# A change to a kernel

A Trainium2 kernel in raw Bass. Each change is traced through the code before it is run; then its result is given, and at the end why.

## The inputs

From the reference program:

~~~python
D_MODEL = 1024
BATCH = 1
SEQ = 512
DEPTH = 2
SSM_WIDTH = D_MODEL // 2
SSM_GROUP = 16
SSM_GROUPS = SSM_WIDTH // SSM_GROUP
SSM_STATE = 64
POOL_WIDTH = D_MODEL // 2
POOL_WINDOWS = (2, 4, 8, 16)
POOL_GROUP = POOL_WIDTH // len(POOL_WINDOWS)
HEAD_DIM = 64
N_HEADS = (D_MODEL // 2) // HEAD_DIM
N_KV_HEADS = 2
GQA_GROUP = N_HEADS // N_KV_HEADS
ATTN_WIDTH = N_HEADS * HEAD_DIM
KV_WIDTH = N_KV_HEADS * HEAD_DIM
BRANCH_WIDTH = D_MODEL // 2
N_BRANCH = 3
CMP_BLOCK = 32
CMP_STRIDE = 16
CMP_HIDDEN = 256
SEL_BLOCK = 64
SEL_TOP = 16
WINDOW = 512
Q_BLOCK = 64
ROPE_THETA = 10000.0
FF_HIDDEN = -(-8 * D_MODEL // (3 * 256)) * 256
DEEPNORM_ALPHA = (2 * DEPTH) ** 0.25
DEEPNORM_BETA = (8 * DEPTH) ** -0.25
LN_EPS = 1e-5
NEG = -1e30
IN_SIZES = (SSM_WIDTH, POOL_WIDTH, ATTN_WIDTH) + (KV_WIDTH,) * 6 + (3 * N_HEADS, N_BRANCH * D_MODEL)
IN_WIDTH = sum(IN_SIZES)
IN_OFFSETS = tuple(sum(IN_SIZES[:i + 1]) for i in range(len(IN_SIZES) - 1))
~~~

The reference program's inputs, by name, type and shape:

~~~text
x: float32 [1, 512, 1024]
positions: int32 [1, 512]
w_in: float32 [2, 1024, 5400]
ssm_a_re: float32 [2, 32, 64]
ssm_a_im: float32 [2, 32, 64]
ssm_log_dt: float32 [2, 32]
ssm_b_re: float32 [2, 32, 64, 16]
ssm_b_im: float32 [2, 32, 64, 16]
ssm_c_re: float32 [2, 32, 16, 64]
ssm_c_im: float32 [2, 32, 16, 64]
ssm_d: float32 [2, 512]
ssm_w_glu: float32 [2, 512, 1024]
pool_w: float32 [2, 4, 128, 128]
pool_scale: float32 [2, 512]
cmp_pos: float32 [2, 2, 32, 64]
cmp_w1: float32 [2, 2, 2048, 256]
cmp_b1: float32 [2, 2, 256]
cmp_w2: float32 [2, 2, 256, 64]
w_branch: float32 [2, 3, 512, 1024]
w_out: float32 [2, 1024, 1024]
ln_g: float32 [2, 2, 1024]
ln_b: float32 [2, 2, 1024]
ffn_w_in: float32 [2, 1024, 5632]
ffn_w_out: float32 [2, 2816, 1024]
~~~

## The kernel

This version passes the check below. Parts that the changes do not touch are left out, as marked.

~~~python
import math
from contextlib import ExitStack
import numpy as np
import concourse.bass as bass
from concourse import mybir
D, S, L, P = 1024, 512, 2, 128
KD = D // P
FF = 2816
KF = FF // P
HD, CH, NCMP, CSTR = 64, 256, 31, 16
NP = 32
SG, SC, SN = 32, 16, 64
# ... lines 13 to 24 left out
NQ = (KF - 2) // 2
NV = 7 * NQ
# ... lines 27 to 35 left out
OF = OO + NO
OG = OF + NF
NSLAB = OG + NG
NST = NSLAB - NV + 4 * NQ
QUADS = OF + 4
# ... lines 41 to 43 left out
FF_OUTS = NQ + 2
# ... lines 45 to 58 left out
def build_program(nc, wstream, w1s, smalls, norms, normrows, consts, xin, xtok, pos, out):
# ... lines 60 to 64 left out
    ADD, SUB, MUL, MAX, MIN = ALU.add, ALU.subtract, ALU.mult, ALU.max, ALU.min
# ... lines 66 to 70 left out
    def place(name, at, shape, dt=f32):
# ... lines 72 to 89 left out
    raw = own("raw", [P, 2, 1024])
# ... lines 91 to 131 left out
    at = big_at + 8192 + 10 * S
# ... lines 133 to 144 left out
    at = big_at + 17408
# ... lines 146 to 153 left out
    at = big_at + 4096
# ... lines 155 to 159 left out
    at = xf_at
# ... lines 161 to 165 left out
    at = big_at + 8192
# ... lines 167 to 179 left out
    at = ys_at
# ... lines 181 to 190 left out
    at = big_at + 12288
# ... lines 192 to 233 left out
    a11 = place("a11", big_at + 15360, [P, 1024])
    a21 = place("a21", ys_at + 2048, [P, 1024])
# ... lines 236 to 241 left out
    with ctx:
        ps = ctx.enter_context(nc.psum_tensor("ps", [P, 8, S], f32))
        def sem(name):
            return ctx.enter_context(nc.semaphore(name))
        raw_loaded = [sem("raw_loaded_even"), sem("raw_loaded_odd")]
        hi_ready, lo_ready, slab_done = sem("hi_ready"), sem("lo_ready"), sem("slab_done")
        act_out_freed, dve_out_freed = sem("act_out_freed"), sem("dve_out_freed")
        x_in = [sem("x_in_%d" % g) for g in range(4)]
        x_hi, x_ready = sem("x_hi"), sem("x_ready")
        consts_in, small_head_in, small_in = sem("consts_in"), sem("small_head_in"), sem("small_in")
        w1_in = [sem("w1_keys_in"), sem("w1_values_in")]
        rope_arg, rope_done = sem("rope_arg"), sem("rope_done")
        toep_zero = sem("toep_zero")
        qgate_psum, qgate_copied, qgate_tok, qgate_tanh = (sem(n) for n in ("qgate_psum", "qgate_copied", "qgate_tok", "qgate_tanh"))
        k_shifted, krot_done = [sem("k_rope_shifted"), sem("k_cmp_shifted")], sem("krot_done")
        vtok_psum, vtok_ready = sem("vtok_psum"), sem("vtok_ready")
        z_perm, z_ready = sem("z_perm"), sem("z_ready")
        z2_in = [sem("z2_keys_in"), sem("z2_values_in")]
        hid_tok, hid_copied, hid_psum, hid_biased, hid_ready = (
            sem(n) for n in ("hid_tok", "hid_copied", "hid_psum", "hid_biased", "hid_ready"))
        kc_psum, kc_ready = sem("kc_psum"), sem("kc_ready")
        masks_ready = sem("masks_ready")
        gelu_arg, gelu_tanh = sem("gelu_arg"), sem("gelu_tanh")
        dt_ready, angle_ready, sincos_ready = (sem(n) for n in ("dt_ready", "angle_ready", "sincos_ready"))
        lam_ready, eph_ready = (sem(n) for n in ("lam_ready", "eph_ready"))
        u_stored, u8_in = sem("u_stored"), [sem("u8_in_%d" % j) for j in range(4)]
        mats_even_ready, vt_psum, vt_ready, ka_psum, ka_copied, k_stored, k_zeroed = (
            sem(n) for n in ("mats_even_ready", "vt_psum", "vt_ready", "ka_psum", "ka_copied", "k_stored", "k_zeroed"))
        mats_ready = [mats_even_ready, sem("mats_odd_ready")]
        vmat_ready = sem("vmat_ready")
        toep_in = [sem("toep_in_even"), sem("toep_in_odd")]
        x_state_psum, x_state_taken, h_ready, y_psum, y8_ready, yt_psum, yfm_in = (sem(n) for n in ("x_state_psum", "x_state_taken", "h_ready", "y_psum", "y8_ready", "yt_psum", "yfm_in"))
        ygelu_ready, ys_hi, ys_ready = sem("ygelu_ready"), sem("ys_hi"), sem("ys_ready")
        qrot_psum, q_shifted, q_ready = sem("qrot_psum"), sem("q_shifted"), sem("q_ready")
        keys_split, keys_moved = sem("keys_split"), sem("keys_moved")
        cs_psum, cs_taken, cs_shift, cs_exp, cs_ready, cs_tpsum, cs_tready = (
            sem(n) for n in ("cs_psum", "cs_taken", "cs_shift", "cs_exp", "cs_ready", "cs_tpsum", "cs_tready"))
        s_psum, s_max, s_exp, s_ratio, p_first, p_second, s_tpsum, pt_first, pt_second, o_psum, o_hi, o_ready = (
            sem(n) for n in ("s_psum", "s_max", "s_exp", "s_ratio", "p_first", "p_second", "s_tpsum", "pt_first", "pt_second", "o_psum", "o_hi", "o_ready"))
        pool_ready, mix_psum, mix_hi_ready, mix_ready = sem("pool_ready"), sem("mix_psum"), sem("mix_hi_ready"), sem("mix_ready")
        glu_tanh, glu_raw, glu_hi, glu_ready = sem("glu_tanh"), sem("glu_raw"), sem("glu_hi"), sem("glu_ready")
        mg_tanh, mg_raw, mg_hi, mg_ready = sem("mg_tanh"), sem("mg_raw"), sem("mg_hi"), sem("mg_ready")
        t_psum, ln_var, ln_sd, ln_scalars, ln_first, ln_second, xt_psum, ln_x = (
# ... lines 285 to 291 stand in the diff
        rows_in, dressed, seeded = sem("rows_in"), sem("dressed"), sem("seeded")
        out_done = sem("out_done")
        block = ctx.enter_context(nc.Block())
        def tile_bank(fh, t):
            return 4 + t if fh == 0 else t
        def turned_bank(half, g):
            return (4, 5, 0, 1)[g] if half == 0 else (6, 7, 2, 3)[g]
        def f_bank(c):
            return (4, 5, 2, 3)[c]
        def quad_banks(q):
            return (6, 7, 4, 5) if q % 2 == 0 else (0, 1, 2, 3)
        def a22(q):
            return a_x[q % 2][:, :]
        def a12(q):
            return a_x[1 - q % 2][:, :]
        def quad_weights(q, v):
            return (a11[:, :], raw[:, 1, :], raw[:, 0, :], a12(q), a21[:, :], raw[:, 1, :], a22(q))[v]
        def quad_hi(w):
            return (wq_h[:, :], whi[:, 0, :], whi[:, 1, :])[w % 3]
        def quad_lo(w):
            return (wq_l[:, :], wlo[:, 0, :], wlo[:, 1, :])[w % 3]
        def quad_slab(l, q, v):
            return l * NSLAB + QUADS + 7 * q + v
        def first_half(buf, q):
            return buf[:, 2 * q + 2:2 * q + 4, 0:256]
        def second_half(buf, q):
            return buf[:, 2 * q + 2:2 * q + 4, 256:512]
        def two(x):
            return x.rearrange("p (f n) -> p f n", f=2)
        def token_view(buf, half, g):
            return buf[:, 2 * half:2 * half + 2, 2 * P * g:2 * P * g + 2 * P].rearrange("p t (m j) -> p m t j", j=P)
        def block_view(buf, half, g):
            return buf[:, 2 * g:2 * g + 2, 2 * P * half:2 * P * half + 2 * P].rearrange("p m (t j) -> p m t j", j=P)
        def b1_bank(i):
            return (0, 4, 0, 2, 4, 0, 2, 4, 0, 2, 0)[i]
        def unit_part(j, u):
            if j == 3 or u < 2:
                return u // 2, 4 * (u % 2), 4 * (u % 2) + 4
            return ((1, 0, 3), (1, 3, 6), (1, 6, 8), (2, 0, 2), (2, 2, 5), (2, 5, 8))[u - 2]
        def sbank(i):
            return 4 if i % 2 == 0 else 0
        def turned_at(i, kv):
            n = P * (i % 8 // 2 + 1)
            return (2, n * kv) if n <= S // 2 else (2 + kv, 0)
        def mix_bank(g):
            return (4, 5, 6, 4)[g]
        def first_slab(j):
            return OAT + 3 * j
        def att_bufs(j):
            return qraws[j % 2], qsh_b if j else qsh_a, pc_b if j else pc_a
        def smv(name, *shape):
            a, b = SM[name]
            v = sm[:, a:b]
            if len(shape) == 2:
                v = v.rearrange("p (a b) -> p a b", a=shape[0])
            return v
        def cnv(name):
            a, b = CN[name]
            return cn[:, a:b]
        def par_c(name, j):
            return smv(name, GP, SC)[:, 4 * j:4 * j + 4, :]
        def over(tab, q, n, j):
            return tab[:, q, 0:n, 4 * j:4 * j + 4].rearrange("p t g -> p g t").unsqueeze(3).to_broadcast([P, 4, n, SC])
        def taps(x, n):
            return x.unsqueeze(2).to_broadcast([P, 4, n, SC])
        v4 = "p (g t c) -> p g t c"
        def bc(ap, axis, n):
            v = ap.unsqueeze(axis)
            shape = list(v.shape)
            shape[axis] = n
            return v.to_broadcast(shape)
        @block.sync
        def _(sp):
            sp.dma_start(raw[:, 0, :], wstream[0, :, :]).then_inc(raw_loaded[0], 16)
            sp.wait_ge(x_hi, 2)
            sp.dma_start(raw[:, 1, :], wstream[1, :, :]).then_inc(raw_loaded[1], 16)
            def load_slab(n, s, skipped):
# ... lines 369 to 382 stand in the diff
                sp.dma_start(a21[:, :], wstream[at + 2, :, :]).then_inc(a21_in, 16)
                if q:
                    sp.wait_ge(lo_ready, quad_slab(l, q - 1, 6) + 3)
                else:
                    sp.wait_ge(t_sum, l * 4 + 4)
                sp.dma_start(a12(q), wstream[at + 1, :, :]).then_inc(a12_in, 16)
            def load_w1(l, m):
                j, part = m // 4, slice(1024 * (m % 4), 1024 * (m % 4) + 1024)
                sp.dma_start(w1[:, j, part], w1s[l * 2 + j, :, part]).then_inc(w1_in[j], 16)
            for l in range(L):
                for c in range(8):
                    load_slab(l * NSLAB + c, c % 2, l * (NSLAB - NST))
                    if c == 2 and l:
                        sp.wait_ge(ln_x, l * 16)
                    if c in (2, 3) and l:
                        for t in (2 * c - 4, 2 * c - 3):
                            sp.dma_start(scr_x[:, t, :], xt[:, t, :]).then_inc(x_stored, 16)
                    if c == 3:
                        sp.wait_ge(slab_done, l * NSLAB + 4)
                    if c in (3, 4, 5, 6):
                        load_w1(l, 2 * c - 6)
                        load_w1(l, 2 * c - 5)
                with sp.Fori(0, (OF + 2 - 8) // 2) as h:
                    for s in range(2):
                        load_slab(l * NSLAB + 8 + h * 2 + s, s, l * (NSLAB - NST))
# ... lines 408 to 414 stand in the diff
                with sp.Fori(0, NG // 2 - (l == L - 1)) as h:
                    for s in range(2):
                        load_slab(l * NSLAB + OG + h * 2 + s, s, (l + 1) * (NSLAB - NST))
            for g in range(4):
                if g % 2 == 0:
                    sp.wait_ge(ln_x, (2 * L - 1) * 8 + g // 2 + 1)
                else:
                    sp.wait_ge(x_ready, 2 * L * 8 + g // 2 + 1)
                cols = slice(2 * P * g, 2 * P * g + 2 * P)
                sp.dma_start(out[:, 0:2, cols], xt[:, 0:2, cols]).then_inc(out_done, 16)
            for t in (2, 3):
                sp.wait_ge(ln_x, (2 * L - 1) * 8 + t + 1)
                sp.dma_start(out[:, t, 0:S], xt[:, t, 0:S]).then_inc(out_done, 16)
                sp.wait_ge(x_ready, 2 * L * 8 + t + 1)
                sp.dma_start(out[:, t, S:], xt[:, t, S:]).then_inc(out_done, 16)
            sp.wait_ge(out_done, 128)
        @block.gpsimd
        def _(pool):
            def wait(signal, value):
                pool.drain()
                pool.wait_ge(signal, value)
                pool.tensor_tensor(carry[:, 0:1], carry[:, 1:2], carry[:, 1:2], ADD)
            head = 3 * GP
            def load_head(l):
                pool.dma_start(sm[:, 0:head], smalls[l, :, 0:head]).then_inc(small_head_in, 16)
            def load_small(l):
                pool.dma_start(sm[:, head:NSM], smalls[l, :, head:NSM]).then_inc(small_in, 16)
            load_head(0)
            pool.memset(toep[:, :, :], 0.0).then_inc(toep_zero, 1)
            pool.memset(carry[:, :], 0.0).then_inc(toep_zero, 1)
            pool.wait_ge(toep_zero, 2)
            wait(x_in[3], 16)
            pool.dma_start(cn[:, :], consts).then_inc(consts_in, 16)
            pool.dma_start(kro[:, 0, :].bitcast(i32), pos.partition_broadcast(P)).then_inc(consts_in, 16)
            pool.dma_start(nrm[:, :, :], norms).then_inc(consts_in, 16)
            load_small(0)
            for j in range(4):
                pool.dma_start(scr_k[j, :, :, 0:P], toep[0:SC, :, :]).then_inc(k_zeroed, 16)
            def tt(o, a, b, op):
                return pool.tensor_tensor(o, a, b, op)
            def cmul(orr, oi, ar, ai, br, bi, t1, t2):
# ... lines 456 to 458 left out
                tt(orr, t1, t2, SUB)
# ... lines 460 to 464 left out
            for l in range(L):
                if l:
                    wait(mix_ready, l * 4 + 1)
                    load_head(l)
                    load_small(l)
                wait(sincos_ready, l + 1)
# ... lines 471 to 475 left out
                    lo, n = slice(1, w + 1), slice(w + 1, 2 * w + 1)
                    pr, pi = bc(php[:, 0, w, :], 1, w), bc(php[:, 1, w, :], 1, w)
                    cmul(php[:, 0, n, :], php[:, 1, n, :], php[:, 0, lo, :], php[:, 1, lo, :], pr, pi, lam[:, 0, lo, :], lam[:, 1, lo, :])
                    pool.drain()
                tt(lam[:, 0, :, :], php[:, 0, :, :], rp[:, :, :], MUL)
                tt(lam[:, 1, :, :], php[:, 1, :, :], rp[:, :, :], MUL).then_inc(lam_ready, 1)
                pool.tensor_copy(eph[:, :, :, 1], php[:, :, 8, :])
                pool.drain()
                w = 1
                while 2 * w < NCH:
                    cmul(st[:, 12, :], st[:, 13, :], eph[:, 0, :, w], eph[:, 1, :, w], eph[:, 0, :, w], eph[:, 1, :, w], st[:, 14, :], st[:, 15, :])
                    pool.drain()
                    w *= 2
                    old, new = slice(0, w), slice(w, 2 * w)
                    cmul(eph[:, 0, :, new], eph[:, 1, :, new], eph[:, 0, :, old], eph[:, 1, :, old],
                         bc(st[:, 12, :], 2, w), bc(st[:, 13, :], 2, w), r8m[:, :, 0:w], r8m[:, :, w:2 * w])
                    pool.drain()
                pool.tensor_copy(r8m[:, :, :], bc(rp[:, 8, :], 2, NCH))
                pool.drain()
                pool.memset(r8m[:, :, 0:1], 0.0).then_inc(eph_ready, 1)
                wait(krot_done, l * 3 + 3)
                pool.wait_ge(kc_psum, l + 1)
                pool.wait_ge(mats_ready[0], l * 2 + 1)
                pool.wait_ge(toep_in[0], l * 32 + 16)
                for rows in (slice(0, HD), slice(HD, P)):
                    pool.dma_start(kro_b[rows, :, :], kro[HD:P, :, :]).then_inc(keys_moved, 16)
                wait(keys_moved, l * 48 + 32)
                pool.dma_start(kro[HD:P, :, :], kro[0:HD, :, :]).then_inc(keys_moved, 16)
                def shift_q(j):
                    slab = first_slab(j - 1)
                    wait(act_out_freed, l * ACT_OUTS + 2 + (slab + 1))
                    q, q_shift, _ = att_bufs(j)
                    for a in range(0, P, HD):
                        h = HD // 2
                        pool.dma_start(q_shift[a:a + h, :], q[a + h:a + HD, :]).then_inc(q_shifted, 16)
                        pool.dma_start(q_shift[a + h:a + HD, :], q[a:a + h, :]).then_inc(q_shifted, 16)
                shift_q(1)
                shift_q(2)
                shift_q(3)
                for t in range(4):
                    wait(slab_done, l * NSLAB + OC + 15 + t // 2 + 3)
                    pool.dma_start(xt[:, t, :], (scr_x if l else xtok)[:, t, :]).then_inc(x_back, 16)
# ... lines 518 to 523 stand in the diff
                for i, (blk, k) in enumerate(blocks):
                    wh = whi[:, slot, blk * P:blk * P + P]
                    wl = wlo[:, slot, blk * P:blk * P + P]
                    pe.matmul(ps[:, bank, :], wh, hi[:, k, :], start=first and i == 0, stop=False)
                    pe.matmul(ps[:, bank, :], wh, lo[:, k, :], start=False, stop=False)
                    m = pe.matmul(ps[:, bank, :], wl, hi[:, k, :], start=False, stop=last and i == len(blocks) - 1)
                return m
            def x_slab(h, c, bank, freed, o):
                pe.wait_ge(lo_ready, h * 2 + (c + 3))
                pe.wait_ge(freed, o)
                products(bank, c % 2, [(k, k) for k in range(KD)], xh, xl).then_inc(slab_done, 1)
            def x_quarter(n, half, g, x_before):
                cols = slice(2 * P * half, 2 * P * half + 2 * P)
                dst = ps[:, 4 + n % 2, cols]
                pe.wait_ge(x_ready, x_before + 4 * half + g + 1)
                for k in (2 * g, 2 * g + 1):
                    opens = k == 0 and half == 0
                    if x_before:
                        wh, wl = whi_end[:, 1 + n % 2, k * P:k * P + P], wlo_end[:, 1 + n % 2, k * P:k * P + P]
                    else:
                        wh, wl = whi[:, n % 2, k * P:k * P + P], wlo[:, n % 2, k * P:k * P + P]
                    pe.matmul(dst, wh, xh[:, k, cols], start=opens, stop=False, skip_group_check=half == 1)
                    pe.matmul(dst, wh, xl[:, k, cols], start=False, stop=False, skip_group_check=half == 1)
                    m = pe.matmul(dst, wl, xh[:, k, cols], start=False, stop=k == KD - 1, skip_group_check=half == 1)
                return m
            def residual(n, fh):
                if n != 2:
                    pe.wait_ge(seeded, (8 * n if n < 2 else 16) + 4 * fh + 4)
                    return
                if fh == 0:
                    pe.wait_ge(x_back, (n // 2 + 1) * 64)
                for t in range(4):
                    for m in range(4):
                        pe.matmul(ps[:, tile_bank(fh, t), P * m:P * m + P], xt[:, t, P * (4 * fh + m):P * (4 * fh + m) + P], ident,
                                  start=m == 0, stop=False, is_transpose=True)
            def token_products(seed, high, low, fh, t, k0, hi, lo, last, parts=(0, 1)):
                dst = ps[:, tile_bank(fh, t), :]
                for q in parts:
                    a, b = hi[:, k0 + q, P * t:P * t + P], lo[:, k0 + q, P * t:P * t + P]
                    wh, wl = high[:, S * q:S * q + S], low[:, S * q:S * q + S]
                    pe.matmul(dst, a, wh, start=False, stop=False, skip_group_check=seed)
                    pe.matmul(dst, a, wl, start=False, stop=False, skip_group_check=seed)
# ... lines 566 to 585 left out
            def to_tokens(n, at, pairs, hi, lo, freed, taken, each, rt):
                for fh in range(2):
# ... lines 588 to 590 left out
                    for s in range(pairs - 3 * fh):
                        c = at + fh * pairs + s
                        pe.wait_ge(lo_ready, c + 3)
# ... lines 594 to 601 left out
                for s in range(3):
                    pe.wait_ge(lo_ready, b - 2 + s + 3)
# ... lines 604 to 617 left out
            def first_slabs():
                pe.wait_ge(lo_ready, 3)
                for g in range(4):
                    x_quarter(0, 0, g, 0)
                pe.wait_ge(lo_ready, 4)
# ... lines 623 to 628 left out
            def first_pair(n, at, rt):
                pe.wait_ge(lo_ready, at + 3)
                for g in range(4):
                    x_quarter(at, 0, g, n * 8)
                pe.wait_ge(lo_ready, at + 4)
# ... lines 634 to 644 left out
            for l in range(L):
# ... lines 646 to 844 left out
                def part_slab(n, k0, k1):
                    if k0 == 0:
                        pe.wait_ge(lo_ready, l * NSLAB + (n + 3))
# ... lines 848 to 870 left out
                for i in range(32):
# ... lines 872 to 891 left out
                    elif j == 3:
# ... lines 893 to 905 left out
                with pe.Fori(0, NGL // 2) as i:
# ... lines 907 to 909 left out
                    for c in range(2):
                        pe.wait_ge(lo_ready, h * 2 + (c + 3))
# ... lines 912 to 916 left out
                for c in range(2 * NC):
# ... lines 918 to 923 left out
                    pe.wait_ge(lo_ready, l * NSLAB + OC + c + 3)
# ... lines 925 to 937 left out
                def quad_product(q, v, bank, hi, lo, opens=False):
                    w = 7 * q + v
                    pe.wait_ge(lo_ready, quad_slab(l, q, v) + 3)
# ... lines 941 to 954 left out
                for q in range(NQ):
                    a, e, c, b = quad_banks(q)
                    done = l * NQ + q
                    pe.wait_ge(ff_out, l * FF_OUTS + q + 1)
                    quad_product(q, 0, a, *x_block(0, 0), opens=True)
                    pe.wait_ge(t_ready, l * 4 + 1)
                    quad_product(q, 1, e, *t_block(0), opens=True)
                    pe.wait_ge(t_ready, l * 4 + 2)
                    pe.wait_ge(quad_act, 5 * done + 1)
                    quad_product(q, 2, c, *t_block(1))
                    quad_product(q, 3, a, *x_block(1, 0))
                    pe.wait_ge(t_ready, l * 4 + 3)
                    pe.wait_ge(quad_act, 5 * done + 3)
                    quad_product(q, 4, c, *t_block(2))
                    quad_product(q, 5, b, *x_block(1, 1))
                    pe.wait_ge(t_ready, l * 4 + 4)
                    pe.wait_ge(quad_added, 2 * done + 1)
# ... lines 972 to 975 left out
        def _(act):
# ... lines 977 to 979 left out
            def split_hi(h, c):
                act.wait_ge(raw_loaded[c % 2], loads(h + (c // 2 + 1)))
                act.wait_ge(slab_done, h * 2 + (c + 1))
                act.activation(whi[:, c % 2, :], raw[:, c % 2, :], ACT.Copy).then_inc(hi_ready, 1)
            def split_end_hi(c, slot, free):
                act.wait_ge(raw_loaded[c % 2], loads(c // 2 + 1))
                act.wait_ge(slab_done, free + 3)
                act.activation(whi_end[:, slot, :], raw[:, c % 2, :], ACT.Copy).then_inc(hi_ready, 1)
            def split_next_hi(c, free):
                act.wait_ge(raw_loaded[c % 2], loads(c // 2 + 1))
                act.wait_ge(slab_done, free + 3)
                act.activation(whi[:, c % 2, :], raw[:, c % 2, :], ACT.Copy).then_inc(hi_ready, 1)
# ... lines 992 to 1070 left out
            for l in range(L):
# ... lines 1072 to 1202 left out
                def b1_out(i):
# ... lines 1204 to 1206 left out
                    elif i < 8 and i % 2 == 0:
# ... lines 1208 to 1331 left out
                        act.activation(gt[:, :], ps[:, 2 * c + 1, :], ACT.Tanh, scale=0.5).then_inc(glu_tanh, 1)
                        act.wait_ge(glu_raw, l * 4 + i * 2 + (c + 1))
                        act.activation(glh[:, ds(i * 2 + c, 1), :].rearrange("p a n -> p (a n)"), gv[:, :], ACT.Copy, scale=0.5).then_inc(glu_hi, 1)
                def merged_hi(pr):
                    act.wait_ge(mg_raw, l * 4 + pr + 1)
                    act.activation(mgh[:, 2 * pr:2 * pr + 2, :], acc[:, :, :], ACT.Copy, scale=0.5 / ALPHA).then_inc(mg_hi, 1)
                for c in range(2 * NC):
                    split_hi(hl_ + OC // 2, c + 1)
                    if c % 5 == 3:
                        slab_out(hl_ + OC // 2, c)
                        act.activation(tg2[:, :, :].rearrange("p b n -> p (b n)"), ps[:, 0:2, :].rearrange("p b n -> p (b n)"), ACT.Tanh, scale=0.5)\
                           .then_inc(mg_tanh, 1)
                    if c % 5 == 0 and c:
                        merged_hi(c // 5 - 1)
                    if l == 0 and c == 2 * NC - 2:
                        act.wait_ge(x_back, 64)
                        seeds(0, (0, 1))
                    if l == 0 and c == 2 * NC - 1:
                        seeds(0, (2, 3))
                for c in range(1, NO - 1):
                    split_hi(0, l * NSLAB + OO + c)
                    if c == 1:
                        merged_hi(3)
                    if c == 2 and l == 0:
                        act.wait_ge(dve_out_freed, l * DVE_OUTS + 4 + DF)
                        seeds(1)
                stage_splits(l * NSLAB + OO, KD // 2, False)
                ln_part(l * 2, l * NSLAB + OF, xt)
                def pair_tanh(i, buf):
                    act.wait_ge(slab_done, l * NSLAB + OF + 2 * i + 3)
                    act.activation(buf[:, :], ps[:, f_bank(2 * i), :], ACT.Tanh, scale=0.5).then_inc(ff_tanh, 1)
                def token_hi(i):
                    act.wait_ge(t_sum, l * 4 + i + 1)
                    act.activation(tok_h[i][:, :, :], tok_f[i][:, :, :], ACT.Copy).then_inc(t_hi, 1)
                def quad_split_hi(q, v):
                    if v > 6:
                        q, v = q + 1, v - 7
                    done, n = l * NQ + q, quad_slab(l, q, v)
                    if q == NQ:
                        act.wait_ge(raw_loaded[v], loads(n // 2 + 1))
                        act.wait_ge(slab_done, n)
                        act.activation(whi[:, v, :], raw[:, v, :], ACT.Copy).then_inc(hi_ready, 1)
# ... lines 1374 to 1381 stand in the diff
                    act.wait_ge(ff_out, l * FF_OUTS + (s + 2 if s < 4 else FF_OUTS))
                    if s < 4:
                        act.wait_ge(slab_done, quad_slab(l, NQ - 1, 1 + s // 2) + 3)
                    act.activation(hh[:, 2 * s:2 * s + 2, :], hid_f[:, 2 * s:2 * s + 2, :], ACT.Copy, scale=0.5 / ALPHA).then_inc(hs_hi, 1)
                for i in range(2):
                    token_hi(i)
                act.wait_ge(t_sum, l * 4 + 4)
                quad_split_hi(0, 0)
                pair_tanh(0, ft)
                quad_split_hi(0, 1)
                for i in range(2, 4):
                    token_hi(i)
                for q in range(NQ):
                    last = q == NQ - 1
                    a, e, c, b = quad_banks(q)
                    done, outs = l * NQ + q, l * FF_OUTS + q + 2
                    quad_split_hi(q, 2)
                    if q == 0:
                        pair_tanh(1, p5)
                    act.wait_ge(slab_done, quad_slab(l, q, 0) + 3)
                    act.activation(ps[:, c, :], ps[:, a, :], ACT.Copy).then_inc(quad_act, 1)
                    quad_split_hi(q, 3)
                    if q:
                        act.wait_ge(gated_second, done)
                    else:
                        act.wait_ge(ff_out, outs)
                    act.wait_ge(slab_done, quad_slab(l, q, 1) + 3)
                    act.activation(p5[:, :], ps[:, e, :], ACT.Copy).then_inc(quad_act, 1)
                    quad_split_hi(q, 4)
                    if last:
                        act.wait_ge(ff_out, outs)
                        act.wait_ge(dressed, l * KD + 4)
                        seeds(0, (0,))
                    act.wait_ge(slab_done, quad_slab(l, q, 2) + 3)
                    act.activation(ps[:, b, :], ps[:, c, :], ACT.Copy).then_inc(quad_act, 1)
                    quad_split_hi(q, 5)
                    if last:
                        seeds(0, (1, 2))
                    quad_split_hi(q, 6)
                    act.wait_ge(ff_out, outs)
                    act.wait_ge(slab_done, quad_slab(l, q, 3) + 3)
                    act.activation(ft[:, :], ps[:, a, :], ACT.Tanh, scale=0.5).then_inc(quad_act, 1)
# ... lines 1424 to 1431 left out
                    act.wait_ge(quad_added, 2 * done + 2)
# ... lines 1433 to 1445 left out
        def _(dve):
            def split_lo(h, c):
                dve.wait_ge(hi_ready, h * 2 + (c + 1))
                dve.tensor_tensor(wlo[:, c % 2, :], raw[:, c % 2, :], whi[:, c % 2, :].bitcast(f32), SUB).then_inc(lo_ready, 1)
            def split_end_lo(c, slot):
                dve.wait_ge(hi_ready, c + 1)
                dve.tensor_tensor(wlo_end[:, slot, :], raw[:, c % 2, :], whi_end[:, slot, :].bitcast(f32), SUB).then_inc(lo_ready, 1)
            def slab_out(h, c):
                dve.wait_ge(slab_done, h * 2 + (c + 3))
            def tt(o, a, b, op):
                return dve.tensor_tensor(o, a, b, op)
            def cmul(orr, oi, ar, ai, br, bi, t1, t2, conj=False, neg_i=False):
# ... lines 1458 to 1460 left out
                tt(orr, t1, t2, ADD if conj else SUB)
# ... lines 1462 to 1465 left out
                if neg_i:
                    return dve.scalar_tensor_tensor(oi, t1, -1.0, t2, MUL, SUB)
                return tt(oi, t1, t2, SUB if conj else ADD)
            def cmul4(orr, oi, ar, ai, br, bi, t, conj=False, taken=None):
# ... lines 1470 to 1476 left out
                tt(orr, t[0], t[1], ADD if conj else SUB)
                return tt(oi, t[2], t[3], SUB if conj else ADD)
            def turns(x, k):
                dve.tensor_scalar(k, x, 1.0 / (2 * math.pi), MAGIC, MUL, ADD)
                dve.drain()
                dve.tensor_scalar(k, k, MAGIC, None, SUB)
# ... lines 1483 to 1493 left out
            def first_stats(done):
                dve.wait_ge(slab_done, done)
                for t in range(4):
                    dve.bn_stats(lnst[:, t, 0, :], ps[:, tile_bank(0, t), :])
            def second_stats(n, t, done):
                if t < 3:
                    dve.wait_ge(t_psum, n * 3 + t + 1)
                else:
                    dve.wait_ge(slab_done, done)
# ... lines 1503 to 1515 left out
            def last_scalars(t):
# ... lines 1517 to 1523 left out
                dve.tensor_scalar(xt[:, t, 0:S], ps[:, tile_bank(0, t), :], lnmv[:, t, 0:1], lnrs[:, t:t + 1], SUB, MUL).then_inc(ln_first, 1)
# ... lines 1525 to 1532 left out
            def halves(n, half, g, rt, last):
# ... lines 1534 to 1546 left out
                tt(block_view(xl, half, g), x, hi.bitcast(f32), SUB).then_inc(x_ready, 1)
            def ln_part(n, next_slab, rt):
                def first_columns(half):
                    for t in (2 * half, 2 * half + 1):
                        x = dve.tensor_scalar(rt[:, t, 0:S], ps[:, tile_bank(0, t), :], lnmv[:, t, 0:1], lnrs[:, t:t + 1], SUB, MUL)
# ... lines 1552 to 1580 left out
            dve.memset(tiny[:, 0:1], 0.0).then_inc(lo_ready, 2)
# ... lines 1582 to 1603 left out
            for q in range(4):
# ... lines 1605 to 1608 left out
                tt(xl[:, v[0], v[1]].rearrange(four, j=P), x, xh[:, v[0], v[1]].rearrange(four, j=P).bitcast(f32), SUB).then_inc(x_ready, 2)
# ... lines 1610 to 1612 left out
            for l in range(L):
# ... lines 1614 to 1655 left out
                def coefficients():
                    dve.wait_ge(lam_ready, l + 1)
                    dve.tensor_scalar(st[:, 5, :], lam[:, 0, 1, :], 1.0, None, SUB)
# ... lines 1659 to 1721 left out
                def key_parts():
# ... lines 1723 to 1728 left out
                    for v in range(2):
                        x = tt(k_low[v][:, :, :], whole[v][:, :, :], k_high[v][:, :, :].bitcast(f32), SUB)
# ... lines 1731 to 1809 left out
                def query_low(j):
                    q = att_bufs(j)[0]
                    dve.drain()
                    for v in range(2):
                        rows, other = slice(HD * v, HD * v + HD), slice(HD - HD * v, P - HD * v)
                        x = tt(q_parts[j][v][other, :], q[rows, :], q_parts[j][v][rows, :].bitcast(f32), SUB)
# ... lines 1816 to 1825 left out
                def compressed_shift(j):
# ... lines 1827 to 1830 left out
                    tt(pc[:, :, :, :], pc[:, :, :, :], per_column(mc), SUB).then_inc(cs_shift, 1)
# ... lines 1832 to 1858 left out
                def heads_low(j):
                    dve.wait_ge(o_hi, l * 4 + (j + 1))
                    tt(nsl[:, j, :], ps[:, 7, :], nsh[:, j, :].bitcast(f32), SUB).then_inc(o_ready, 1)
# ... lines 1862 to 1872 left out
                def gelu_low(j):
                    dve.wait_ge(ys_hi, l * 4 + (j + 1))
                    dve.scalar_tensor_tensor(ysl[:, j, :].rearrange("p (n t) -> p n t", t=TAP), ygt[:, :].rearrange("p (t n) -> p n t", n=NCH), 0.5,
                                             ysh[:, j, :].rearrange("p (n t) -> p n t", t=TAP).bitcast(f32), MUL, SUB).then_inc(ys_ready, 1)
# ... lines 1877 to 1893 left out
                def pool_means(g):
# ... lines 1895 to 1898 left out
                    dve.scalar_tensor_tensor(pla[:, g, w:S], v[:, w:S], 1.0 / w, upool[:, g, w:S], MUL, SUB)
                    dve.drain()
                    return tt(pla[:, g, 0:w], v[:, 0:w], upool[:, g, 0:w], SUB)
                def mix_low(g):
                    dve.wait_ge(mix_hi_ready, l * 4 + (g + 1))
                    dve.scalar_tensor_tensor(pll[:, g, :], ps[:, mix_bank(g), :], smv("psc")[:, g:g + 1], plh[:, g, :].bitcast(f32), MUL, SUB)\
# ... lines 1905 to 1955 left out
                with dve.Fori(0, NGL // 2) as i:
                    h = hl_ + OGL // 2 + i
                    for c in range(2):
# ... lines 1959 to 1963 left out
                        dve.scalar_tensor_tensor(gll[:, o, :].rearrange("p a n -> p (a n)"), gv[:, :], 0.5,
                                                 glh[:, o, :].rearrange("p a n -> p (a n)").bitcast(f32), MUL, SUB).then_inc(glu_ready, 1)
                        dve.drain()
                        dve.memset(tiny[:, 0:1], 0.0).then_inc(dve_out_freed, 2)
                def low_parts(pr):
                    dve.wait_ge(mg_hi, l * 4 + pr + 1)
                    dve.scalar_tensor_tensor(mgl[:, 2 * pr:2 * pr + 2, :], acc[:, :, :], 0.5 / ALPHA, mgh[:, 2 * pr:2 * pr + 2, :].bitcast(f32), MUL, SUB)\
# ... lines 1971 to 2005 left out
                            low_parts(3)
                    split_end_lo(b, 0)
                    if not last:
                        split_end_lo(b + 1, 1)
                stage(l * NSLAB + OO, KD // 2, True)
                ln_part(l * 2, l * NSLAB + OF, xt)
                def dress(i, step):
                    cols = slice(i * P, i * P + P)
                    if step == 0:
                        tt(xt[:, :, cols], xt[:, :, cols], bc(gain_rows[:, cols], 1, 4), MUL)
                    else:
                        dve.drain()
                        tt(xt[:, :, cols], xt[:, :, cols], bc(shift_rows[:, cols], 1, 4), ADD).then_inc(dressed, 1)
                def x_quadrant(kb, half):
                    return xg[:, 2 * half:2 * half + 2, S * kb:S * kb + S].rearrange("p t (m j) -> p m t j", j=P)
                def t_view(i):
                    return tok_f[i][:, :, :].rearrange("p m (t j) -> p m t j", j=P)
                def token_lo(i):
                    dve.wait_ge(t_hi, l * 4 + i + 1)
                    tt(tok_l[i][:, :, :], tok_f[i][:, :, :], tok_h[i][:, :, :].bitcast(f32), SUB).then_inc(t_ready, 1)
                def pair_out(i, buf):
                    dve.wait_ge(ff_tanh, l * 2 + i + 1)
                    dve.scalar_tensor_tensor(buf[:, :], buf[:, :], 1.0, ps[:, f_bank(2 * i), :], ADD, MUL)
                    dve.drain()
                    dve.wait_ge(slab_done, l * NSLAB + OF + 2 * i + 4)
                    tt(hid_f[:, i, :], buf[:, :], ps[:, f_bank(2 * i + 1), :], MUL).then_inc(ff_out, 1)
                def quad_split_lo(q, v):
                    if v > 6:
                        q, v = q + 1, v - 7
                    dve.wait_ge(hi_ready, quad_slab(l, q, v) + 1)
                    if q == NQ:
                        tt(wlo[:, v, :], raw[:, v, :], whi[:, v, :].bitcast(f32), SUB).then_inc(lo_ready, 1)
                        return
                    w = 7 * q + v
                    tt(quad_lo(w), quad_weights(q, v), quad_hi(w).bitcast(f32), SUB).then_inc(lo_ready, 1)
                def sum_1(q):
                    dve.drain()
                    dve.wait_ge(a22_in, 16 * (l * NQ + q + 1))
                    dve.wait_ge(a21_in, 16 * (l * NQ + q + 1))
                    tt(raw[:, 1, :], a21[:, :], a22(q), ADD).then_inc(w_sums, 1)
                def sum_2(q):
# ... lines 2047 to 2059 stand in the diff
                    dve.wait_ge(slab_done, quad_slab(l, q, 4) + 3)
                    tt(second_half(hid_f, q), two(p5[:, :]), two(ps[:, c, :]), ADD).then_inc(quad_added, 1)
                def second_gate(q):
                    b = quad_banks(q)[3]
                    dve.wait_ge(slab_done, quad_slab(l, q, 5) + 3)
                    tt(first_half(hid_f, q), two(p5[:, :]), two(ps[:, b, :]), ADD).then_inc(quad_added, 1)
                def first_gated(q):
                    a = quad_banks(q)[0]
                    dve.wait_ge(quad_act, 5 * (l * NQ + q) + 4)
                    dve.scalar_tensor_tensor(ft[:, :], ft[:, :], 1.0, ps[:, a, :], ADD, MUL)
                def second_gated(q):
                    dve.wait_ge(quad_act, 5 * (l * NQ + q) + 5)
                    dve.scalar_tensor_tensor(first_half(hid_f, q), two(p5[:, :]), 1.0, first_half(hid_f, q), ADD, MUL).then_inc(gated_second, 1)
                def second_out(q):
                    dve.drain()
                    tt(second_half(hid_f, q), first_half(hid_f, q), second_half(hid_f, q), MUL)
                def first_out(q):
                    c = quad_banks(q)[2]
                    dve.drain()
                    dve.wait_ge(slab_done, quad_slab(l, q, 6) + 3)
                    tt(first_half(hid_f, q), two(ft[:, :]), two(ps[:, c, :]), MUL).then_inc(ff_out, 1)
                def hidden_lo(s):
                    dve.wait_ge(hs_hi, l * (KF // 2) + s + 1)
                    part = slice(2 * s, 2 * s + 2)
                    dve.scalar_tensor_tensor(hl[:, part, :], hid_f[:, part, :], 0.5 / ALPHA, hh[:, part, :].bitcast(f32), MUL, SUB)\
                       .then_inc(hs_ready, 1)
                tt(t_view(0), x_quadrant(0, 1), x_quadrant(0, 0), SUB).then_inc(t_sum, 1)
                dve.drain()
                tt(t_view(1), x_quadrant(1, 1), t_view(0), SUB).then_inc(t_sum, 1)
                tt(t_view(2), x_quadrant(1, 1), x_quadrant(0, 1), SUB).then_inc(t_sum, 1)
                dve.drain()
                tt(t_view(3), x_quadrant(1, 0), t_view(1), SUB).then_inc(t_sum, 1)
                sum_1(0)
                token_lo(0)
                quad_split_lo(0, 0)
                pair_out(0, ft)
                sum_2(0)
                quad_split_lo(0, 1)
                token_lo(1)
                for q in range(NQ):
                    last = q == NQ - 1
                    if q:
                        second_gated(q - 1)
                    quad_split_lo(q, 2)
                    if q:
                        second_out(q - 1)
# ... lines 2106 to 2116 stand in the diff
                    if q == 3:
                        dve.wait_ge(rows_in, (l + 1) * 32)
                    if 3 <= q < 7:
                        dress(q - 3, 0)
                        dress(q - 3, 1)
                    quad_split_lo(q, 5)
                    quad_split_lo(q, 6)
                    first_gated(q)
                    second_up(q)
                    if not last:
                        sum_1(q + 1)
                    quad_split_lo(q, 7)
                    if last:
                        hidden_lo(0)
                    else:
                        sum_2(q + 1)
                    second_gate(q)
                    quad_split_lo(q, 8)
                    if last:
                        hidden_lo(1)
                second_gated(NQ - 1)
                second_out(NQ - 1)
                first_out(NQ - 1)
                hidden_lo(2)
                hidden_lo(3)
                def out_extra(c):
                    if c < KF // 2 - 2:
                        hidden_lo(c + 2)
                    if c < 6:
                        dress(c + 2, 0)
                        dress(c + 2, 1)
                stage(l * NSLAB + OG, KF // 2, last=l == L - 1, c0=2, extra=out_extra)
                ln_part(l * 2 + 1, (l + 1) * NSLAB, xt)
def packed(v):
    f = np.float32
    w_in, w_br = v["w_in"], v["w_branch"]
    heads = np.concatenate([np.r_[h * HD:(h + 1) * HD] for j in range(4) for h in (j, j + 4)])
    stream = np.zeros((L, NST, P, 8, P), f)
    def chunks(w, cols):
        return w[:, cols].reshape(-1, P, len(cols)).transpose(1, 0, 2)
    for l in range(L):
        n = 0
# ... lines 2159 to 2213 left out
        assert n == NST
# ... lines 2215 to 2273 left out
    return {"wstream": stream.reshape(L * NST, P, 1024), "w1s": w1s, "smalls": sm, "norms": norms, "normrows": normrows, "consts": cn,
# ... lines 2275 to 2286 left out
~~~

## The check

Each version is built for the chip and then run in the instruction-level simulator with its race detector on. The run must end, and the outputs must be finite and agree with the reference within bounds. A version can fail by a data race, a semaphore race, a deadlock, NaN or inf, wrong values, a read of memory that it has not written, or a refusal by the build. The simulator fills memory that was never written with NaN and refuses most reads of bytes that still belong to an earlier tile.

## Change 1, to the kernel above

~~~diff
--- before.py
+++ after.py
@@ -285,7 +285,7 @@
             sem(n) for n in ("t_psum", "ln_var", "ln_sd", "ln_scalars", "ln_first", "ln_second", "xt_psum", "ln_x"))
         ff_tanh, ff_out = sem("ff_tanh"), sem("ff_out")
         a11_in, a12_in, a21_in, a22_in = (sem(n) for n in ("a11_in", "a12_in", "a21_in", "a22_in"))
-        w_sums, t_sum, t_hi, t_ready = (sem(n) for n in ("w_sums", "t_sum", "t_hi", "t_ready"))
+        w_sums, p_sums, t_sum, t_hi, t_ready = (sem(n) for n in ("w_sums", "p_sums", "t_sum", "t_hi", "t_ready"))
         quad_act, quad_added, gated_second = (sem(n) for n in ("quad_act", "quad_added", "gated_second"))
         hs_hi, hs_ready = sem("hs_hi"), sem("hs_ready")
         x_stored, x_back = sem("x_stored"), sem("x_back")
@@ -369,14 +369,15 @@
                 sp.wait_ge(lo_ready, n + 3)
                 sp.dma_start(raw[:, s, :], wstream[ds(n + (2 - skipped), 1), :, :].rearrange("a p n -> p (a n)")).then_inc(raw_loaded[s], 16)
             def load_quad(l, q):
-                at, done = l * NST + QUADS + 4 * q, 4 * (l * NQ + q)
+                at, done = l * NST + QUADS + 4 * q, 2 * (l * NQ + q)
                 if q == 0:
                     sp.wait_ge(slab_done, l * NSLAB + OF + 2)
                 else:
-                    sp.wait_ge(w_sums, done - 1)
+                    sp.wait_ge(p_sums, done - 1)
                 sp.dma_start(a11[:, :], wstream[at, :, :]).then_inc(a11_in, 16)
                 if q:
-                    sp.wait_ge(w_sums, done)
+                    sp.wait_ge(p_sums, done)
+                    sp.wait_ge(lo_ready, quad_slab(l, q - 1, 3) + 3)
                 sp.dma_start(a22(q), wstream[at + 3, :, :]).then_inc(a22_in, 16)
                 if q:
                     sp.wait_ge(lo_ready, quad_slab(l, q - 1, 4) + 3)
@@ -408,7 +409,8 @@
                 for q in range(NQ):
                     load_quad(l, q)
                 at = l * NST + QUADS + 4 * NQ
-                sp.wait_ge(w_sums, 4 * (l + 1) * NQ)
+                sp.wait_ge(p_sums, 2 * (l + 1) * NQ)
+                sp.wait_ge(lo_ready, quad_slab(l, NQ - 1, 2) + 3)
                 sp.dma_start(raw[:, 0, :], wstream[at, :, :]).then_inc(raw_loaded[0], 16)
                 sp.wait_ge(lo_ready, quad_slab(l, NQ - 1, 5) + 3)
                 sp.dma_start(raw[:, 1, :], wstream[at + 1, :, :]).then_inc(raw_loaded[1], 16)
@@ -518,6 +520,13 @@
                 wait(mg_ready, l * 4 + 4)
                 for r, rows in enumerate((gain_rows, shift_rows)):
                     pool.dma_start(rows[:, :], normrows[l, r, :].partition_broadcast(P)).then_inc(rows_in, 16)
+                for q in range(NQ):
+                    done = l * NQ + q
+                    wait(w_sums, 2 * done + 2)
+                    pool.wait_ge(a12_in, 16 * (done + 1))
+                    pool.wait_ge(lo_ready, quad_slab(l, q, 1) + 3)
+                    tt(a21[:, :], a11[:, :], a21[:, :], SUB).then_inc(p_sums, 1)
+                    tt(raw[:, 1, :], a12(q), raw[:, 0, :], SUB).then_inc(p_sums, 1)
         @block.tensor
         def _(pe):
             def products(bank, slot, blocks, hi, lo, first=True, last=True):
@@ -1374,8 +1383,10 @@
                         return
                     if v in (0, 3, 6):
                         act.wait_ge({0: a11_in, 3: a12_in, 6: a22_in}[v], 16 * (done + 1))
+                    elif v < 3:
+                        act.wait_ge(w_sums, 2 * done + v)
                     else:
-                        act.wait_ge(w_sums, 4 * done + {1: 1, 2: 2, 4: 3, 5: 4}[v])
+                        act.wait_ge(p_sums, 2 * done + v - 3)
                     act.wait_ge(slab_done, n)
                     act.activation(quad_hi(7 * q + v), quad_weights(q, v), ACT.Copy).then_inc(hi_ready, 1)
                 def hidden_hi(s):
@@ -2047,13 +2058,6 @@
                     dve.drain()
                     dve.wait_ge(a11_in, 16 * (l * NQ + q + 1))
                     tt(raw[:, 0, :], raw[:, 1, :], a11[:, :], SUB).then_inc(w_sums, 1)
-                def sum_3(q):
-                    dve.drain()
-                    tt(a21[:, :], a11[:, :], a21[:, :], SUB).then_inc(w_sums, 1)
-                def sum_4(q):
-                    dve.drain()
-                    dve.wait_ge(a12_in, 16 * (l * NQ + q + 1))
-                    tt(raw[:, 1, :], a12(q), raw[:, 0, :], SUB).then_inc(w_sums, 1)
                 def second_up(q):
                     c = quad_banks(q)[2]
                     dve.wait_ge(quad_act, 5 * (l * NQ + q) + 2)
@@ -2106,11 +2110,9 @@
                     else:
                         pair_out(1, p5)
                         token_lo(2)
-                    sum_3(q)
                     quad_split_lo(q, 3)
                     if q:
                         first_out(q - 1)
-                    sum_4(q)
                     quad_split_lo(q, 4)
                     if q == 0:
                         token_lo(3)
~~~

### Trace

1. The diff, in order.
 - `p_sums` joins `w_sums`: one new semaphore.
 - `load_quad`: `done` becomes `2 * (l * NQ + q)`. The `a11` load waits `p_sums >= done - 1`. The `a22(q)` load waits `p_sums >= done` and `lo_ready` for split 3 of q-1.
 - Load of `raw[:, 0, :]` after the quads: `p_sums >= 2 * (l + 1) * NQ` and `lo_ready` for split 2 of the last quad.
 - Pool gains a loop of two subtractions per quad, writing `a21` and `raw[:, 1, :]`.
 - ACT: v 1, 2 wait on `w_sums`; v 4, 5 wait on `p_sums`.
 - DVE loses `sum_3`, `sum_4`, their drains and an `a12_in` wait.

2. Counts. NQ = (22-2)//2 = 10. `w_sums` now rises twice a quad on DVE (`sum_1`, `sum_2`), and `p_sums` twice on Pool.
 - q=0, l=0: v=1 waits `w_sums` 1, v=2 waits 2. v=4 waits `p_sums` 4-3 = 1, v=5 waits 2.
 - q=5: done=5, giving 11, 12 and 11, 12.
 - l=1, q=9: done=19, giving 39, 40 and 39, 40. The total is 40.
 - The SP wait after the quads is 20 for l=0 and 40 for l=1.
 Every printed target equals the count reached by the intended sum.

3. First Pool subtraction, `tt(a21[:, :], a11[:, :], a21[:, :], SUB)`. Who else touches `a21`? `sum_1(q)` reads it on DVE, and `wait(w_sums, 2 * done + 2)` covers both DVE sums. The DMAs into `a21` and `a11` were awaited by DVE through `a21_in` and `a11_in` before those sums, so their data is present by the same chain. Both operands are fp32 SBUF tiles; the Trainium skill's GPSIMD page bars PSUM operands, and there are none. The input and output patterns coincide exactly.

4. Second subtraction, `tt(raw[:, 1, :], a12(q), raw[:, 0, :], SUB)`. Old readers of `raw[:, 1, :]` are `sum_2(q)`, ACT split 1 and DVE split 1. The first is covered by `w_sums`. Split 1 is covered by `pool.wait_ge(lo_ready, quad_slab(l, q, 1) + 3)`: `lo_ready` starts at 2 and gains one per slab, so slab n finishing means n+3. DVE split 1 itself waits on ACT's `hi_ready`. The `a12_in` wait of 16*(done+1) moved to Pool, and `raw[:, 0, :]` comes from `sum_2`. All three operands are settled.

5. Could `a11` be reloaded too soon? Readers of `a11` for q-1 are split 0 on ACT and DVE, `sum_2` and the Pool subtraction. For q=1 the load waits `p_sums >= 1`, the first Pool subtraction of q=0. That subtraction sits behind the Pool waits for `w_sums` 2 and for slab 1 in `lo_ready`; slab 1 includes slab 0. For l=1, q=9 it waits 37, likewise the first subtraction of q=8. Closed by Pool's two waits.

6. The `a22(q)` load reuses storage: `a12(q-1)` is `a_x[1 - (q-1) % 2]`, equal to `a_x[q % 2]`. For q=1 both are `a_x[1]`. Readers of `a12(0)` are the second Pool subtraction and split 3. Formerly `sum_4` followed `quad_split_lo(q, 3)` on DVE, so one count was enough. Pool can now finish before split 3, so is the split exposed? The added `sp.wait_ge(lo_ready, quad_slab(l, q - 1, 3) + 3)` covers DVE and, through `hi_ready`, ACT.

7. The remaining loads: `a21` waits for split 4 of q-1, which needs `hi_ready`, which needs `p_sums`, so the Pool write is behind it. `a12(q)` overwrites `a22(q-1)` after split 6, and Pool never reads `a22`. The load of `raw[:, 0, :]` after q=9 needs the second subtraction (`p_sums` 20 or 40) and split 2; both waits are present. The load of `raw[:, 1, :]` waits for split 5, downstream of Pool's last write.

8. DVE overwriting what Pool still uses: `sum_1(q+1)` writes `raw[:, 1, :]` and `sum_2(q+1)` writes `raw[:, 0, :]`, which Pool reads in q. Both follow `quad_split_lo(q, 5)`, which waits for ACT's split 5, which waits `p_sums >= 2 * done + 2`. The read and write of Pool's second instruction are complete by then.

9. Two Pool instructions follow each other without a drain. The first writes `a21`; the second reads neither `a21` nor anything the first wrote. The GPSIMD page warns that consecutive Pool instructions are no barrier between cores, but there is no shared write here, and each core keeps its own partitions. `p_sums` 1 precedes 2 since each core works FIFO and completion needs all eight. The next quad begins with `wait`, which drains. Its `carry` instruction touches no sum operand; `carry` was zeroed at the start. The two bare `wait_ge` lines then hold the sequencer before both subtractions.

10. Removed DVE drains. Did a neighbour rely on them? `second_out` and `first_out` have their own. `pair_out` has its own before the product. Splits read bytes passed through ACT's `hi_ready`. `first_gated` and `second_gated` wait on `quad_act`. `second_gate` writes `first_half`; `second_gated` reads it after ACT waited `quad_added` and raised `quad_act`, whose count 5 the gate awaits. `dress` drains before its addition, and `sum_1`, `sum_2` keep theirs. No read after write is left bare.

11. A cycle? Pool for q needs `sum_2(q)`, the `a12` load and split 1. DVE issues `sum_2(q+1)` and then `quad_split_lo(q, 8)`, slab 1 of q+1, before it meets split 4 of q+1. The `a12(q)` load needs split 6 of q-1, already past. The `a22(q+1)` load needs split 3 and the Pool sums of q, and `sum_1(q+1)` asks for it only after split 6 of q. For q=0, Pool arrives after `mg_ready` and has already issued the `rows_in` DMAs that DVE awaits at q=3. After q=9 it moves on to layer 1; the printed quad code asks for nothing from that later Pool work. No edge points back.

12. Left-out lines: any use of `w_sums` there cannot be checked, nor can the later owners of the placed memory. In the printed code, Pool's last accesses lie behind splits 4 and 5 of the last quad, so work following those slabs is ordered. About 150 named semaphores plus one remain below the 256 on the core, of which some are reserved.

13. Weighing. No fault was found. The riskiest new access is the reload of `a_x[q % 2]` against split 3, now that Pool can outrun DVE; the new `lo_ready` wait on slab 3 closes it. Next is Pool's overwrite of `raw[:, 1, :]`, closed by the wait on slab 1. The arithmetic and operand order of both sums are unchanged. The forecast is that the version passes, with small doubt over unseen lines.

Verdict before the run: it passes the check (chance of passing: 88 in 100).

### Result

The version passed the check. It also gave the right result on a Trainium2 chip.

## Why change 1 passed

A near version failed with a data race:

~~~text
RaceCondition: Single-core race (core 0)
WRITE(a_x1_178) without proper synchronization with prior op READ(a_x1_178) which is Activation instruction #437, but this WRITE is only synchronized with Activation instructions through #431. The current op is SDMA packets on HWDGE queue of SP (qSPDynamicHW) engines 0,1,2,3,4,5,6,7,8,9,10,11,12,13,14,15 (#83 on engine 0).
Prior Instruction I-13246 : ACT Activation wait:S[slab_done]>=73 out=[dt.float32r@wq_h_179_set:[[1024, 128], [1, 1024]]] in=[dt.float32@a_x1_178_set:[[1024, 128], [1, 1024]], 0, 1, 0] func=ActivationFunctionType.Copy  update:S[hi_ready]++1
[cut]
~~~

From that version to this one:

~~~diff
--- before.py
+++ after.py
@@ -378,4 +378,5 @@
                 if q:
                     sp.wait_ge(p_sums, done)
+                    sp.wait_ge(lo_ready, quad_slab(l, q - 1, 3) + 3)
                 sp.dma_start(a22(q), wstream[at + 3, :, :]).then_inc(a22_in, 16)
                 if q:
@@ -410,4 +411,5 @@
                 at = l * NST + QUADS + 4 * NQ
                 sp.wait_ge(p_sums, 2 * (l + 1) * NQ)
+                sp.wait_ge(lo_ready, quad_slab(l, NQ - 1, 2) + 3)
                 sp.dma_start(raw[:, 0, :], wstream[at, :, :]).then_inc(raw_loaded[0], 16)
                 sp.wait_ge(lo_ready, quad_slab(l, NQ - 1, 5) + 3)
~~~

The riskiest place is the load of `a22(q)`. It overwrites `a12(q-1)`, since both are `a_x[q % 2]`. In the passing kernel, `sum_4(q)` came after `quad_split_lo(q, 3)` on DVE. That split waits for ACT's `hi_ready`, so the last `w_sums` count also covered both readers in split 3. Pool's second subtraction waits only for `w_sums`, `a12_in` and split 1, so `p_sums` no longer covers split 3. The line that restores the order is `sp.wait_ge(lo_ready, quad_slab(l, q - 1, 3) + 3)`.

The near version lacked that line. Its message names an ACT Copy from `a_x1_178` into `wq_h_179` against SP's DMA write. Split 3 of quad 0 fits: `quad_hi(3)` is `wq_h` and `a12(0)` is `a_x[1]`, which `a22(1)` reloads. The quad index is likely, since the message does not state it. The deciding rule is from the code and message: the waits before the reload must together cover every engine's read of the buffer.

The other added line guards `raw[:, 0, :]` against split 2 of the last quad in the same way. The message does not show that pair, and a version with only that line missing is not run.

Pool's own overwrite of `raw[:, 1, :]` is held by `pool.wait_ge(lo_ready, quad_slab(l, q, 1) + 3)`.

The trace in hindsight. The forecast was right. Step 6 decided it: Pool "can now finish before split 3", closed by the added `lo_ready` wait; step 7 found the matching guard for `raw[:, 0, :]`.

One false count, step 12: "About 150 named semaphores plus one". The printed declarations give 140 before the change and 141 after, still below the 256 on the core, of which some are reserved.

Step 10's "whose count 5 the gate awaits" rests partly on left-out ACT lines: the wait for `quad_added` is printed, the fifth `quad_act` increment is not. Step 12 names its own left-out lines. The pass settles these doubts for the simulator, and the chip run gave right results for the version as run.

To carry over. When a computation moves to another engine and its semaphore releases a buffer, list every reader that the old engine's program order had placed before that increment, and check that the reload now waits for each one.
